# Transformer block: windowed attention, output projection and convolved gated feed-forward

A Trainium2 kernel in Tile, and a series of changes to it. Each change is traced through the code, then its result is given.

The kernel runs one transformer block on 1152 tokens, 1024 of a prompt and 128 of eight samples, and splits the fp32 operands of its projections into a high and a low float32r part so that three matmuls stand for one product. After the mixing phase, the output projection runs in three groups of three token tiles: `out_rows` accumulates in PSUM, `add_x` adds the residual, and `turn` normalises and transposes each tile into `HH` and `HL` and stores a copy in the DRAM tiles `xnd`. The feed-forward part runs two column pairs directly and the others as Strassen-like block products from the sums `T1` to `T4`, with a convolution and a gate, and stores its result in `md`. The down projection repeats the block scheme in eight PSUM accumulators `X` and `Y`, and `finish` normalises and stores the rows. Tile derives the semaphores from the recorded accesses, and a slot passes to its next tile only after all accesses of the earlier one.

## The inputs

The reference program's inputs, by name, type and shape:

~~~text
x_prompt: float32 [1, 1024, 1024]
x_sample: float32 [8, 16, 1024]
cache_attn_k: float32 [1, 8, 512, 8, 64]
cache_attn_v: float32 [1, 8, 512, 8, 64]
state_mix_conv: float32 [1, 8, 2, 512]
state_ffn_conv: float32 [1, 8, 2, 5632]
ln1: float32 [1, 1024]
w_in: float32 [1, 1024, 3072]
rel_table: float32 [1, 8, 257]
conv_w: float32 [1, 3, 512]
attn_g: float32 [1, 512]
conv_g: float32 [1, 512]
w_out: float32 [1, 1024, 1024]
ln2: float32 [1, 1024]
w_up: float32 [1, 1024, 5632]
fconv_w: float32 [1, 3, 5632]
fconv_b: float32 [1, 5632]
w_down: float32 [1, 2816, 1024]
final_norm: float32 [1024]
~~~

## The kernel

This version passes the check below. Parts that the changes do not touch are left out, as marked.

~~~python
from collections import deque
from contextlib import ExitStack
import numpy as np
import concourse.bass as bass
import concourse.tile as tile
from concourse import mybir
from concourse._compat import with_exitstack
F32 = mybir.dt.float32
R32 = mybir.dt.float32r
AF = mybir.ActivationFunctionType
ALU = mybir.AluOpType
P = 128
D = 1024
KT = 8
NB = 3
GT = 288
BT = 384
TOK = 1152
SEQ = 1024
NS = 8
TS = 16
NF = 22
PAIRS = 4
PAST = 512
NK = PAST + TS
EXT = 2 + SEQ + NS * (TS + 2)
CV = EXT - 2
EPS = 1e-6
NEG = -1e30
HT = TOK // 2
CH = HT // 2
NT = TOK // P
NCONV = 2
C_ID, C_ONE, C_IND, C_SM, C_SC, C_END = 0, 128, 129, 193, 197, 198
SFILL = (2, 1, 2, 1, 2, 1, 2, 1)
def PLAN(v, qk, mx):
    return [(v, 0, 9, 4), (qk, 1, 6, 14), (v, 1, 9, 22), (qk, 2, 6, 30), (mx, 0, 9, 40), (qk, 3, 6, 46), (mx, 1, 9, 62)]
def ext_parts(t, b):
    if b < 2:
        return [((0, BT), t[:, 2 + b * BT : 2 + (b + 1) * BT])]
    smp = t[:, 2 + SEQ :].rearrange("p (s w) -> p s w", w=TS + 2)
    return [((0, 256), t[:, 2 + 768 : 2 + SEQ]), ((256, 384), smp[:, :, 2 : TS + 2])]
def conv_parts(t, b):
    if b < 2:
        return [((0, BT), t[:, b * BT : (b + 1) * BT])]
    smp = t[:, 2 + SEQ : 2 + SEQ + NS * (TS + 2)].rearrange("p (s w) -> p s w", w=TS + 2)
    return [((0, 256), t[:, 768:SEQ]), ((256, 384), smp[:, :, 0:TS])]
def like(ap, ref):
    if len(ref.shape) == 3:
        return ap.rearrange("p (s t) -> p s t", t=TS)
    return ap
@with_exitstack
def body(ctx: ExitStack, tc: tile.TileContext, A: dict):
    nc = tc.nc
    PSUM = bass.MemoryType.PSUM
    act, vec, pool, pe, sync = nc.scalar, nc.vector, nc.gpsimd, nc.tensor, nc.sync
    cp = ctx.enter_context(tc.tile_pool(name="cp", bufs=1))
    dp = ctx.enter_context(tc.tile_pool(name="dp", bufs=1, space=bass.MemoryType.DRAM))
    early = ctx.enter_context(ExitStack())
    wp = early.enter_context(tc.tile_pool(name="wp", bufs=2))
    hp = early.enter_context(tc.tile_pool(name="hp", bufs=5))
    spst = ctx.enter_context(ExitStack())
    pa = spst.enter_context(tc.tile_pool(name="pa", bufs=4, space=PSUM))
    x2d = [dp.tile([P, D], F32, name=f"x2d{t}", tag=f"x2d{t}") for t in range(NT)]
    xnd = [dp.tile([P, 4, TOK], F32, name=f"xnd{n}", tag=f"xnd{n}") for n in range(2)]
    md = [dp.tile([P, TOK], F32, name=f"md{f}", tag=f"md{f}") for f in range(NF)]
    cst = cp.tile([P, C_END], F32, name="cst")
    vecs = cp.tile([P, 16], F32, name="vecs")
    cw = cp.tile([P, 4, 3], F32, name="cw")
    chist = cp.tile([P, 4, NS, 2], F32, name="chist")
    cpst = cp.tile([P, 4, 2], F32, name="cpst")
    RT = cp.tile([P, 9], F32, name="RT")
    ident = cst[:, C_ID : C_ID + P]
    selc = cst[:, C_SC : C_SC + 1]
    allone = cp.tile([P, 32], F32, name="allone")
# ... lines 76 to 79 left out
    def bank(name):
        return pa.tile([P, 512], F32, tag="a", name=name)
    def load_w(src, wh=None, wl=None, then=None):
        wr = wp.tile([P, 1024], F32, tag="wr", name="wr")
        if wh is None:
            wh = wp.tile([P, 1024], R32, tag="wh", name="wh")
            wl = wp.tile([P, 1024], R32, tag="wl", name="wl")
        for c in (slice(0, 512), slice(512, 1024)) if then else (slice(0, 1024),):
            sync.dma_start(wr[:, c], src[:, c])
            if then and c.start == 0:
                then()
            act.activation(wh[:, c], wr[:, c], AF.Copy)
            vec.tensor_tensor(wl[:, c], wr[:, c], wh[:, c].bitcast(F32), ALU.subtract)
        return wh, wl
    def mm3(ps, lh, ll, rh, rl, start, stop):
        pe.matmul(ps, lh, rh, start=start, stop=False)
        pe.matmul(ps, lh, rl, start=False, stop=False)
        pe.matmul(ps, ll, rh, start=False, stop=stop)
    def wide_mm3(ps, lh, ll, wh, wl, start, stop):
        for l, w, x, y in ((lh, wh, start, False), (lh, wl, False, False), (ll, wh, False, stop)):
            for n in range(2):
                pe.matmul(ps[n], l, w[:, 512 * n : 512 * n + 512], start=x, stop=y)
    def unit(w, H, L, b, ks=range(KT), ps=None):
        wh, wl = w
        ps = bank("pu")[:, :BT] if ps is None else ps
# ... lines 105 to 109 left out
    def rsqrt(tp, ve, out=None, npart=P, tag="h", width=BT, bufs=3):
        r = tp.tile([P, width], F32, tag=tag, name="rsr", bufs=bufs)[:npart, : ve.shape[1]]
        t = tp.tile([P, width], F32, tag=tag, name="rst", bufs=bufs)[:npart, : ve.shape[1]]
        act.activation(r, ve, AF.Sqrt)
        vec.reciprocal(r, r)
        vec.tensor_tensor(t, r, r, ALU.mult)
        vec.scalar_tensor_tensor(t, t, -0.5, ve, ALU.mult, ALU.mult)
        out = r if out is None else out
        vec.scalar_tensor_tensor(out, t, 1.5, r, ALU.add, ALU.mult)
        return out
    def rstd_of(tp, rows, weight, rt, bank):
# ... lines 121 to 124 left out
        ve = tp.tile([P, 9], F32, tag="rv", name="ve", bufs=3)[:, :n]
# ... lines 126 to 129 left out
        for lo in range(0, n, per):
            ps = bank("rb")
            for t in range(lo, lo + per):
                d = tp.tile([P, P], F32, tag="s", name="rd", bufs=4)
                vec.tensor_scalar(d, ident, 0.0, rt[:, t : t + 1], ALU.mult, ALU.add)
                pe.matmul(ps[:, (t - lo) * P : (t - lo + 1) * P], d, ident, start=True, stop=True)
            yield lo // per, ps[:, : per * P]
    def block_rstd(tp, part, sq, rt, bank):
        st = bank("st")
        n = part.shape[1]
# ... lines 140 to 147 left out
    XH = [hp.tile([P, 4, TOK], R32, tag="H", name=f"XH{i}") for i in range(2)]
    XL = [hp.tile([P, 4, TOK], R32, tag="H", name=f"XL{i}") for i in range(2)]
    def xh(k):
        return XH[k // 4][:, k % 4]
    def xl(k):
        return XL[k // 4][:, k % 4]
    AR = hp.tile([P, 4, TOK], F32, tag="H", name="AR")
    with ExitStack() as s2:
        p2a = s2.enter_context(tc.tile_pool(name="p2a", bufs=1))
        p2 = s2.enter_context(tc.tile_pool(name="p2", bufs=1))
        pst = spst.enter_context(tc.tile_pool(name="pst", bufs=1, space=PSUM))
        def big(dt=F32, name="t"):
            return p2.tile([P, EXT], dt, tag="t", name=name, bufs=4)
        def small(name, dt=F32):
            return p2.tile([P, BT], dt, tag="h", name=name, bufs=3)
        def scrap(name):
            return p2.tile([P, P], F32, tag="s", name=name, bufs=4)
        def half(name):
            return p2.tile([P, 9 * 256], F32, tag="V2", name=name, bufs=2)
        def x_tiles():
            return [p2a.tile([P, 2, BT], F32, tag="k4", name="xr", bufs=6) for _ in range(4)]
        def load_x(b, xr, qs=range(4)):
            for q in qs:
                sync.dma_start(xr[q], A["x"][b, :, 2 * q : 2 * q + 2])
            return xr
# ... lines 173 to 182 left out
        def rstd_x(b, xr):
            *_, ps = block_rstd(p2, small("rp"), lambda k: xr[k // 2][:, k % 2], RT[:, 3 * b : 3 * b + 3], wide)
            vec.tensor_copy(RB[:, b * BT : (b + 1) * BT], ps)
        def wide(name):
            return pst.tile([P, 1024], F32, tag="T" if name == "rs" else "S", name=name)
# ... lines 188 to 210 left out
        def norm_pair(kind, n):
            if kind == "a":
                srcs, gains = [AR[:, 2 * n + m] for m in range(2)], again
            else:
                srcs, gains = [ZH[n][:, m * TOK : (m + 1) * TOK] for m in range(2)], cgain
            defer(1, lambda: defer(3, group_norm(srcs, [gains[:, 2 * n + m : 2 * n + m + 1] for m in range(2)])))
        VH = {}
        def v_tile(hf, w, tt):
            ps = bank("pv")[:, :256]
            for k in range(KT):
# ... lines 221 to 226 left out
            act.activation(VH[hf][:, tt * 256 : (tt + 1) * 256], ps, AF.Copy, scale=RT[:, tt : tt + 1])
        def v_done(hf):
            v = VH[hf].rearrange("p (t c) -> p t c", t=9)
            pool.dma_start(A["vout"][:, :, hf * 256 : (hf + 1) * 256], v[:, 4:9])
            pool.tensor_copy(VS[:, hf * 256 : (hf + 1) * 256], v[:, 8])
        def v_half(hf):
            w = [load_w(A["wv"][hf, q]) for q in range(2)]
            VH[hf] = half(f"VH{hf}")
# ... lines 235 to 239 left out
        selr = p2.tile([P, 2, P], R32, name="selr")
        RB = p2.tile([P, TOK], F32, name="RB")
        NKt = p2.tile([P, PAIRS, P], F32, name="NKt")
        VS = p2.tile([P, 512], F32, name="VS")
        QK = {}
        def q_block(w, QF, b, ps=None):
            ps = unit(w, xh, xl, b) if ps is None else ps
            bs = slice(b * BT, (b + 1) * BT)
            vec.scalar_tensor_tensor(QF[:, bs], ps, 0.125, RB[:, bs], ALU.mult, ALU.mult)
        def k_block(w, KF, b, ps=None):
            ps = unit(w, xh, xl, b) if ps is None else ps
            bs = slice(b * BT, (b + 1) * BT)
            vec.tensor_tensor(KF[:, bs], ps, RB[:, bs], ALU.mult)
        def qk_done(g, QF, KF):
            pool.dma_start(A["kout"][g], KF[:, 512:TOK])
            pool.tensor_copy(AR[:, g, SEQ:TOK], QF[:, SEQ:TOK])
            pool.tensor_copy(NKt[:, g], KF[:, SEQ:TOK])
            QK[g] = QF, KF
        def project_qk(g):
            wq = load_w(A["win"][g])
            QF = big(name="QF")
# ... lines 261 to 264 left out
            KF = big(name="KF")
# ... lines 266 to 270 left out
        def stacks(QF, KF, hd):
            own = slice(64 * hd, 64 * hd + 64)
            oth = slice(64 - 64 * hd, 128 - 64 * hd)
            QS, KH, KL = (p2a.tile([P, SEQ], R32, tag="k4", name=n, bufs=6) for n in ("QS", "KH", "KL"))
# ... lines 275 to 281 left out
        def load_bias(h):
            bt = p2a.tile([P, 640], F32, tag="P", name="bt", bufs=6)
            sync.dma_start(bt, A["tab"][h])
            pool.memset(bt[0:64, 576:640], NEG)
            pool.memset(bt[64:128, 0:64], NEG)
            return bt
        def softmax(S, bias, n, halves):
            SC = p2a.tile([P, 640], F32, tag="P", name="SC", bufs=6)
            nl = p2.tile([P, 2], F32, tag="nl", name="nl", bufs=3)
# ... lines 291 to 304 left out
        def prompt_front(i, st, bt):
            QS, KH, KL = st
            kt0 = max(0, i - 4)
            n = (i - kt0 + 1) * P
            S = pst.tile([P, 1024], F32, tag="S", name="S")
# ... lines 310 to 318 left out
        def prompt_back(SC, n):
            T = pst.tile([P, 1024], F32, tag="T", name="T")
            for c in range(n):
                pe.transpose(T[:, c * P : (c + 1) * P], SC[:, c * P : (c + 1) * P], ident)
            act.activation(SC[:, : n * P], T[:, : n * P], AF.Copy)
        def prompt_pv(h, i, pt):
            O = bank("po")
# ... lines 326 to 339 left out
        def load_kc(g, j):
            KC = []
            for q in range(2):
                kc = p2a.tile([P, 2, NK], F32, tag="k4", name="KC", bufs=6)
# ... lines 344 to 349 left out
        def load_vc(g, j):
            VC = []
            for q in range(2):
                vc = p2a.tile([P, 2, 4, P], F32, tag="k4", name="VC", bufs=6)
# ... lines 354 to 357 left out
        def load_sb(g):
            SB = p2a.tile([P, 640], F32, tag="P", name="SB", bufs=6)
            for s in range(4):
                for hd in range(2):
                    r0 = 32 * s + 16 * hd
                    sync.dma_start(SB[r0 : r0 + 16, :NK], A["tab"][2 * g + hd, 0:TS, :NK])
            return SB
# ... lines 365 to 374 left out
        def sample_front(g, j, SB, KC, qb):
            np_ = scrap("NP").rearrange("p (s t) -> p s t", s=NS)
            pool.memset(np_, 0.0)
            S = pst.tile([P, 1024], F32, tag="S", name="S")
# ... lines 379 to 391 left out
        def sample_t(SC, np_):
            T = pst.tile([P, 1024], F32, tag="T", name="T")
            for c in range(4):
                pe.transpose(T[:, c * P : (c + 1) * P], SC[:, c * P : (c + 1) * P], ident)
            pe.transpose(T[:, 512:640], np_.rearrange("p s t -> p (s t)"), ident)
            act.activation(SC, T[:, :640], AF.Copy)
        def sample_pv(g, j, PT, l, VC):
            O = bank("pso")
# ... lines 400 to 419 left out
        ZH = {}
# ... lines 421 to 461 left out
        def defer(n, f):
            later.append([n, f])
# ... lines 464 to 476 left out
        def drain():
            while fillers:
                fill(1)
# ... lines 480 to 486 left out
        QF, KF = big(name="QF"), big(name="KF")
# ... lines 488 to 517 left out
        pair, prev = [], None
        def finish(prev):
            h, i, p = prev
            prompt_back(p[0], p[2])
            pair.append(p)
# ... lines 523 to 545 left out
        SB = {0: load_sb(0)}
        KC, VC = {order[0]: load_kc(*order[0])}, {order[0]: load_vc(*order[0])}
        QB = {order[0]: load_qb(*order[0])}
# ... lines 549 to 570 left out
        MH, ML = ([hp.tile([P, 4, TOK], R32, tag="H", name=n) for _ in range(2)] for n in ("MH", "ML"))
        def run_later():
            now, later[:] = [f for _, f in later], []
            for f in now:
                f()
        def mh(k):
            return MH[k // 4][:, k % 4]
        def ml(k):
            return ML[k // 4][:, k % 4]
        def split_m(k, parts=1):
            src = AR[:, k] if k < 4 else ZH[(k - 4) // 2][:, (k % 2) * TOK : (k % 2 + 1) * TOK]
            for p in range(parts):
                ps = slice(p * TOK // parts, (p + 1) * TOK // parts)
                act.activation(mh(k)[:, ps], src[:, ps], AF.Copy)
                (pool if k in (2, 3) else vec).tensor_tensor(ml(k)[:, ps], src[:, ps], mh(k)[:, ps].bitcast(F32), ALU.subtract)
        def wide2(name):
            t = wide(name)
            return [t[:, :512], t[:, 512:]]
# ... lines 589 to 591 left out
        acc = {0: wide2("rs"), 1: wide2("rb"), 2: [bank("po2"), bank("po2")]}
        def out_rows(k, ts, acc):
            wh, wl = wo[k]
            for t in ts:
                rows = slice(t * P, (t + 1) * P)
                wide_mm3(acc[t], mh(k)[:, rows], ml(k)[:, rows], wh, wl, k == 0, k == KT - 1)
        def group0(ks):
            for k in ks:
                if k + 1 < KT and k + 1 not in wo:
                    wo[k + 1] = load_w(A["wout"][k + 1])
                out_rows(k, (2, 0, 1), acc)
# ... lines 603 to 609 left out
        run_later()
        assert not later
        for k in (6, 7):
            split_m(k, 3)
        group0((6, 7))
        pool.dma_start(A["cpout"], cpst)
        pool.dma_start(A["csout"], chist)
    def tok_norm(tp, x, ss, t):
        sq = tp.tile([P, D], F32, tag="sq", name="sq")
        act.activation(sq, x, AF.Square, scale=D**-0.5, accum_out=ss[:, t : t + 1])
    def tok_rstd(tp, ss, lo, hi):
        ve = tp.tile([P, 9], F32, tag="rv", name="ve", bufs=6)[:, : hi - lo]
        vec.tensor_scalar(ve, ss[:, lo:hi], EPS, None, ALU.add)
        rsqrt(tp, ve, RT[:, lo:hi], tag="rv", width=9, bufs=6)
    HH, HL = MH, ML
    first = {}
    with ExitStack() as so:
        po = so.enter_context(tc.tile_pool(name="po", bufs=1, reuse_waits="tile"))
        lnb = po.tile([P, D], F32, name="lnb")
        ss = po.tile([P, NT], F32, name="ss")
        sync.dma_start(lnb, A["gains"][0])
        X2 = {}
        def load_xt(t):
            X2[t] = po.tile([P, D], F32, tag="x2", name="x2", bufs=4)
            sync.dma_start(X2[t], A["xt"][t])
        def add_x(t, ps):
            x2 = X2[t]
            for n in range(2):
                c = slice(512 * n, 512 * n + 512)
                vec.tensor_tensor(x2[:, c], ps[n], x2[:, c], ALU.add)
            tok_norm(po, x2, ss, t)
            pool.dma_start(x2d[t], x2)
        def turn(t):
            xn = po.tile([P, D], F32, tag="xn", name="xn", bufs=2)
            vec.scalar_tensor_tensor(xn, X2.pop(t), RT[:, t : t + 1], lnb, ALU.mult, ALU.mult)
            T = quad("T")
            for c in range(KT):
                pe.transpose(T[:, c * P : (c + 1) * P], xn[:, c * P : (c + 1) * P], ident)
            cols = slice(t * P, (t + 1) * P)
            for n in range(2):
                src = T[:, 512 * n : 512 * n + 512].rearrange("p (c t) -> p c t", c=4)
                hi, lo = HH[n][:, :, cols], HL[n][:, :, cols]
                raw = po.tile([P, 4, P], F32, tag="raw", name="raw", bufs=4)
                act.activation(raw, src, AF.Copy)
                act.activation(hi, raw, AF.Copy)
                vec.tensor_tensor(lo, raw, hi.bitcast(F32), ALU.subtract)
                sync.dma_start(xnd[n][:, :, cols], raw)
        for t in (2, 0, 1):
            load_xt(t)
        wo = {k: load_w(A["wout"][k]) for k in range(2)}
        for t in (2, 0, 1):
            add_x(t, acc[t])
        tok_rstd(po, ss, 0, 3)
        spst.close()
        pq = ctx.enter_context(tc.tile_pool(name="pq", bufs=4, space=PSUM, reuse_waits="tile"))
        def quad(name):
            return pq.tile([P, 1024], F32, tag="q", name=name)
        for g in (1, 2):
            ts = range(3 * g, 3 * g + 3)
            for k in range(KT):
                if k + 1 < KT and k + 1 not in wo:
                    wo[k + 1] = load_w(A["wout"][k + 1])
                if k == 0:
                    acc = {}
                    for t in ts:
                        q = quad("acc")
                        acc[t] = [q[:, :512], q[:, 512:]]
                out_rows(k, ts, acc)
                if k in (1, 3, 5):
                    turn(3 * g - 3 + k // 2)
                    load_xt(3 * g + k // 2)
            wo.clear()
            for n in (0, 1):
                if g == 1:
                    wo[n] = load_w(A["wout"][n])
                else:
                    first[n * NF] = load_w(A["wup"][n * NF])
            for t in ts:
                add_x(t, acc[t])
            tok_rstd(po, ss, 3 * g, 3 * g + 3)
        def up_unit(w, hf):
            wh, wl = w
            ps = quad("up")
            for n in range(2):
                bs = slice(hf * HT + n * CH, hf * HT + (n + 1) * CH)
                for k in range(KT):
                    c = slice(k * P, (k + 1) * P)
                    mm3(
                        ps[:, 512 * n : 512 * n + CH],
                        wh[:, c],
                        wl[:, c],
                        HH[k // 4][:, k % 4, bs],
                        HL[k // 4][:, k % 4, bs],
                        k == 0,
                        k == KT - 1,
                    )
            return ps
        ups = {}
        for n in (0, NF):
            ups[n] = up_unit(first[n], 0)
            if n == 0:
                turn(6)
        turn(7)
        turn(8)
    s3 = ctx.enter_context(ExitStack())
    p3 = s3.enter_context(tc.tile_pool(name="p3", bufs=1, reuse_waits="tile"))
    T1 = hp.tile([P, 8, HT], R32, tag="H", name="T1")
    T2, T3, T4 = (p3.tile([P, 8, HT], R32, tag=f"T{n}", name=f"T{n}") for n in (2, 3, 4))
    l1 = p3.tile([P, 1024], R32, name="l1")
    fhist = p3.tile([P, 2 * NF, NS, 2], F32, name="fhist")
    fpst = p3.tile([P, 2 * NF, 2], F32, name="fpst")
    fw = p3.tile([P, 2 * NF, 4], F32, name="fw")
    sync.dma_start(fhist, A["fhist"])
    sync.dma_start(fw, A["fw"])
    def t_sums():
        for k in range(4):
            raw = []
            for tag, i, j in (("sa", 0, 0), ("sb", 0, 1), ("r1", 1, 0), ("r2", 1, 1)):
                r = p3.tile([P, HT], F32, tag=tag, name="raw")
                sync.dma_start(r, xnd[i][:, k, j * HT : (j + 1) * HT])
                raw.append(r)
            b11, b12, b21, b22 = raw
            vec.tensor_tensor(b11, b12, b11, ALU.subtract)
            vec.tensor_tensor(b12, b22, b12, ALU.subtract)
            vec.tensor_tensor(b22, b22, b11, ALU.subtract)
            vec.tensor_tensor(b21, b21, b22, ALU.subtract)
            for T, r in ((T1, b11), (T3, b12), (T2, b22), (T4, b21)):
                act.activation(T[:, k], r, AF.Copy)
                vec.tensor_tensor(T[:, 4 + k], r, T[:, k].bitcast(F32), ALU.subtract)
            yield
    def halves(t):
        return t.rearrange("p (a c) -> p a c", a=2)
    def evict(dst, ps, hf, plus=None):
        if hf == 0:
            parts = [(halves(dst[:, 2 : 2 + HT]), halves(ps)[:, :, :CH], plus and halves(plus))]
        else:
            smp = dst[:, 2 + SEQ :].rearrange("p (s w) -> p s w", w=TS + 2)[:, :, 2 : TS + 2]
            n = SEQ - HT - CH
            parts = [(dst[:, 2 + HT : 2 + HT + CH], ps[:, :CH], plus and plus[:, :CH])]
            parts.append((dst[:, 2 + HT + CH : 2 + SEQ], ps[:, 512 : 512 + n], plus and plus[:, CH : CH + n]))
            parts.append((smp, like(ps[:, 512 + n : 512 + CH], smp), plus and like(plus[:, CH + n :], smp)))
        for d, p, s in parts:
            if s is None:
                act.activation(d, p, AF.Copy)
            else:
                vec.tensor_tensor(d, p, s, ALU.add)
    def new_ext(n):
        ext = p3.tile([P, EXT], F32, tag="eg" if n < NF else "ev", name="ext")
        pool.memset(ext[:, 0:2], 0.0)
        smp = ext[:, 2 + SEQ :].rearrange("p (s w) -> p s w", w=TS + 2)
        pool.tensor_copy(smp[:, :, 0:2], fhist[:, n])
        return ext
    def conv(n, ext):
        smp = ext[:, 2 + SEQ :].rearrange("p (s w) -> p s w", w=TS + 2)
        pool.tensor_copy(fpst[:, n], ext[:, SEQ : SEQ + 2])
        pool.tensor_copy(fhist[:, n], smp[:, :, TS : TS + 2])
        cv = p3.tile([P, EXT], F32, tag="cg" if n < NF else "cv", name="cv")
        act.activation(cv[:, :CV], ext[:, 0:CV], AF.Identity, scale=fw[:, n, 0:1], bias=fw[:, n, 3:4])
        for i in (1, 2):
            vec.scalar_tensor_tensor(cv[:, :CV], ext[:, i : i + CV], fw[:, n, i : i + 1], cv[:, :CV], ALU.mult, ALU.add)
        if n < NF:
            act.activation(cv[:, :CV], cv[:, :CV], AF.Silu)
        return cv
    def gate(f, ga, va):
        vec.tensor_tensor(va[:, :SEQ], ga[:, :SEQ], va[:, :SEQ], ALU.mult)
        gs, vs = (
            t[:, 2 + SEQ : 2 + SEQ + NS * (TS + 2)].rearrange("p (s w) -> p s w", w=TS + 2)[:, :, 0:TS] for t in (ga, va)
        )
        ms = p3.tile([P, P], F32, tag="ms", name="ms")
        vec.tensor_tensor(ms.rearrange("p (s t) -> p s t", t=TS), gs, vs, ALU.mult)
        pool.dma_start(md[f][:, :SEQ], va[:, :SEQ])
        pool.dma_start(md[f][:, SEQ:], ms)
    SH = [HH[0][:, i, HT : HT + 512] for i in range(4)]
    SL = [HL[0][:, i, HT : HT + 512] for i in range(4)]
    class Pair:
        def __init__(self, f):
            self.f = f
            self.w1 = wp.tile([P, 1024], F32, tag="wr", name="w1")
            self.w2 = wp.tile([P, 1024], F32, tag="wh", name="w2")
# ... lines 789 to 792 left out
        def split1(self):
            self.h1 = wp.tile([P, 1024], R32, tag="wl", name="h1")
            act.activation(self.h1, self.w1, AF.Copy)
            vec.tensor_tensor(l1, self.w1, self.h1.bitcast(F32), ALU.subtract)
        def sums(self):
            self.r1, self.r2 = (p3.tile([P, HT], F32, tag=t, name=t)[:, :512] for t in ("r1", "r2"))
            vec.tensor_tensor(self.r1, self.a21, self.a22, ALU.add)
            vec.tensor_tensor(self.r2, self.r1, self.a11, ALU.subtract)
        def split_s(self, i):
            raw = self.r2 if i % 2 else self.r1
            if i == 2:
                vec.tensor_tensor(raw, self.a11, self.a21, ALU.subtract)
            if i == 3:
                vec.tensor_tensor(raw, self.a12, raw, ALU.subtract)
            act.activation(SH[i], raw, AF.Copy)
            vec.tensor_tensor(SL[i], raw, SH[i].bitcast(F32), ALU.subtract)
        def split22(self):
            w = wp.tile([P, 1024], R32, tag="wl", name="w22")
            self.h22, self.l22 = w[:, :512], w[:, 512:]
            act.activation(self.h22, self.a22, AF.Copy)
            vec.tensor_tensor(self.l22, self.a22, self.h22.bitcast(F32), ALU.subtract)
    def product(ps, ah, al, bh, bl, start):
        for n in range(2):
            for k in range(4):
                c = slice(k * P, (k + 1) * P)
                bs = slice(n * CH, (n + 1) * CH)
                dst = ps[:, 512 * n : 512 * n + CH]
                for m, (l, r) in enumerate(((ah, bh), (ah, bl), (al, bh))):
                    pe.matmul(
                        dst,
                        l[:, c],
                        r[:, k, bs],
                        start=start and k == 0 and m == 0,
                        stop=k == 3 and m == 2,
                        skip_group_check=True,
                    )
    def b(i, j):
        return HH[i][:, :, j * HT : (j + 1) * HT], HL[i][:, :, j * HT : (j + 1) * HT]
    def t(T):
        return T[:, :4], T[:, 4:]
    def snap(ps, tag):
        s = p3.tile([P, HT], F32, tag=tag, name="snap")
        act.activation(halves(s), halves(ps)[:, :, :CH], AF.Copy)
        return s
    tail = [None, None]
    early_d = []
    def d_rows(i, f):
        return md[f][:, 512 * i : 512 * i + 512]
    def d_cols(f, j):
        return A["wdn"][f][:, 512 * j : 512 * j + 512]
    def split(dst, raw):
        hi, lo = dst
        act.activation(hi, raw, AF.Copy)
        vec.tensor_tensor(lo, raw, hi.bitcast(F32), ALU.subtract)
        return dst
    class Early:
        def __init__(self, gs, pool_, tag, raw_tag, sample_tag):
            e = pool_.tile([P, 8, HT], R32, tag=tag, name="E").rearrange("p a b -> p (a b)")
            smp = p3.tile([P, HT], F32, tag=sample_tag, name="es")
            self.steps = []
            for n, g in enumerate(gs):
                f, o = NF // 2 + g, n * 2304
                raw = wp.tile([P, 1024], F32, tag=raw_tag, name="er")
                sync.dma_start(raw[:, :512], d_rows(0, f))
                sync.dma_start(raw[:, 512:], d_cols(f, 0))
                sync.dma_start(smp[:, n * P : (n + 1) * P], md[f][:, SEQ:])
                parts = []
                for src, w in ((raw[:, :512], 512), (raw[:, 512:], 512), (smp[:, n * P : (n + 1) * P], P)):
                    parts.append(((e[:, o : o + w], e[:, o + w : o + 2 * w]), src))
                    o += 2 * w
                self.steps.append(parts)
        def split(self):
            return [[split(dst, raw) for dst, raw in parts] for parts in self.steps]
    def fast_pair(p, nxt):
        a, ext = quad("A"), {}
        product(a, p.h1[:, :512], l1[:, :512], *b(0, 0), True)
        after, gate_prev = tail
        after()
        s1 = snap(a, "sa")
        bb = quad("B")
        product(bb, p.h1[:, 512:], l1[:, 512:], *b(1, 0), True)
        gate_prev()
        eg = new_ext(p.f)
        evict(eg, bb, 0, s1)
        if nxt:
            nxt.split1()
        product(a, SH[1], SL[1], *t(T2), False)
        s2 = snap(a, "sb")
        if nxt:
            nxt.sums()
            nxt.split_s(1)
        else:
            early_d.append(Early((0, 1), p3, "T2", "wr", "r1"))
        c = quad("C")
        product(c, SH[0], SL[0], *t(T1), True)
        s5 = snap(c, "sa")
        if nxt:
            nxt.split_s(0)
        else:
            early_d.append(Early((2, 3), hp, "H", "wh", "r2"))
        product(a, SH[2], SL[2], *t(T3), False)
        ev = new_ext(NF + p.f)
        evict(ev, a, 1, s5)
        if nxt:
# ... lines 897 to 901 left out
        else:
            early_d[0] = early_d[0].split()
        ga = conv(p.f, eg)
        if not nxt:
            early_d[1] = early_d[1].split()
        product(a, p.h22, p.l22, *t(T4), False)
        if nxt:
            nxt.split22()
        va = []
        def after():
            evict(ev, a, 0)
            va.append(conv(NF + p.f, ev))
        tail[:] = after, lambda: gate(p.f, ga, va[0])
    making = t_sums()
    p = None
    for f in range(NCONV):
        last = f == NCONV - 1
        ext = {n: new_ext(n) for n in (f, NF + f)}
        w = first if f == 0 else {n: load_w(A["wup"][n]) for n in (f, NF + f)}
        for hf in (1, 0) if last else (0, 1):
            for n in (f, NF + f):
                ps = ups[n] if (f, hf) == (0, 0) else up_unit(w[n], hf)
                evict(ext[n], ps, hf)
                if (f, hf, n) != (0, 0, 0):
                    next(making, None)
                if last and hf == 0:
                    if n == f:
                        p = Pair(NCONV)
# ... lines 930 to 935 left out
        if last:
            p.split_s(2)
            p.split_s(3)
            p.split22()
        va = conv(NF + f, ext[NF + f])
        gate(f, ga, va)
    tail[:] = lambda: None, lambda: None
    while p is not None:
        nxt = Pair(p.f + 1) if p.f + 1 < NF else None
        fast_pair(p, nxt)
        p = nxt
# ... lines 947 to 949 left out
    pool.dma_start(A["fsout"], fhist)
    s3.close()
    early.close()
    p4 = ctx.enter_context(tc.tile_pool(name="p4", bufs=1, reuse_waits="tile"))
    HF = NF // 2
    X, Y = ([quad(n) for _ in range(2)] for n in "XY")
    X, Y = ([q[n // 2][:, 512 * (n % 2) : 512 * (n % 2) + 512] for n in range(4)] for q in (X, Y))
    def flat(name="f"):
        return p4.tile([P, 512], F32, tag="f", name=name, bufs=80)
    def load(src, name="f"):
        t = flat(name)
        sync.dma_start(t, src)
        return t
    def parts(raw):
        return split([p4.tile([P, 512], R32, tag="w", name="w", bufs=16) for _ in range(2)], raw)
    def load_s(f):
        t = p4.tile([P, P], F32, tag="sr", name="sr", bufs=6)
        sync.dma_start(t, md[f][:, SEQ:])
        return t
    def parts_s(raw):
        t = p4.tile([P, 2 * P], R32, tag="sw", name="sw", bufs=4)
        return split((t[:, :P], t[:, P:]), raw)
    def rows(ps, a, b, start, stop):
        for m, (l, r) in enumerate(((a[0], b[0]), (a[0], b[1]), (a[1], b[0]))):
            pe.matmul(ps, l, r, start=start and m == 0, stop=stop and m == 2, skip_group_check=True)
    def d_product(ps, a, b, start, stop):
        for t in range(4):
            c = slice(t * P, (t + 1) * P)
            rows(ps[t], (a[0][:, c], a[1][:, c]), b, start, stop)
    def minus(out, a, b):
        vec.tensor_tensor(out, a, b, ALU.subtract)
    KEPT, YT = {}, {}
    def step_p2(g):
        f = HF + g
        first = g == 0
        last = g == HF - 1
        def fetch():
            return load(d_rows(0, f)), load(d_cols(f, 0)), load_s(f)
        def make(raw):
            return parts(raw[0]), parts(raw[1]), parts_s(raw[2])
        def run(ops):
            a, b, s = ops
            d_product(X, a, b, first, last)
            rows(Y[3], s, b, first, last)
            if last:
                YT["sL"] = flat("y")
                act.activation(YT["sL"], Y[3], AF.Copy)
                for t in range(4):
                    YT[t, 0] = flat("y")
                    act.activation(YT[t, 0], X[t], AF.Copy)
        return fetch, make, run
    def step_p1(g):
        first = g == 0
        last = g == HF - 1
        def fetch():
            KEPT["b11", g] = load(d_cols(g, 0), "b11")
            KEPT["a11", g] = load(d_rows(0, g), "a11")
            return load_s(g)
        def make(raw):
            return parts(KEPT["a11", g]), parts(KEPT["b11", g]), parts_s(raw)
        def run(ops):
            a, b, s = ops
            d_product(Y, a, b, first, last)
            rows(X[0], s, b, first, last)
            if last:
                vec.tensor_tensor(YT["sL"], X[0], YT["sL"], ALU.add)
                for t in range(4):
                    vec.tensor_tensor(YT[t, 0], Y[t], YT[t, 0], ALU.add)
        return fetch, make, run
    def step_p5(g):
        def fetch():
            for n, src in (("a21", d_rows(1, g)), ("a22", d_rows(1, HF + g)), ("b12", d_cols(g, 1)), ("b22", d_cols(HF + g, 1))):
                KEPT[n, g] = load(src, n)
        def make(_):
            s1, t1 = flat("s1"), flat("t1")
            vec.tensor_tensor(s1, KEPT["a21", g], KEPT["a22", g], ALU.add)
            minus(t1, KEPT["b12", g], KEPT["b11", g])
            KEPT["s1", g], KEPT["t1", g] = s1, t1
            return parts(s1), parts(t1)
        def run(ops):
            d_product(X, *ops, g == 0, g == HF - 1)
            if g == HF - 1:
                for t in range(4):
                    YT[4 + t, 1] = flat("y")
                    act.activation(YT[4 + t, 1], X[t], AF.Copy)
        return fetch, make, run
    def step_p6(g):
        def make(_):
            s2, t2 = KEPT.pop(("a22", g)), KEPT.pop(("b11", g))
            minus(s2, KEPT.pop(("s1", g)), KEPT.pop(("a11", g)))
            minus(t2, KEPT.pop(("b22", g)), KEPT.pop(("t1", g)))
            KEPT["s2", g], KEPT["t2", g] = s2, t2
            return parts(s2), parts(t2)
        def run(ops):
            d_product(Y, *ops, False, g == HF - 1)
            if g == HF - 1:
                for t in range(4):
                    YT[t, 1] = flat("y")
                    act.activation(YT[t, 1], Y[t], AF.Copy)
        return None, make, run
    def step_p7(g):
        def fetch():
            return load(d_rows(0, g)), load(d_cols(HF + g, 1))
        def make(raw):
            a, b = raw
            minus(a, a, KEPT.pop(("a21", g)))
            minus(b, b, KEPT.pop(("b12", g)))
            return parts(a), parts(b)
        def run(ops):
            d_product(Y, *ops, False, g == HF - 1)
            if g == HF - 1:
                for t in range(4):
                    vec.tensor_tensor(YT[4 + t, 1], Y[t], YT[4 + t, 1], ALU.add)
        return fetch, make, run
    def step_p4(g):
        def fetch():
            if g == 2:
                for t in range(4):
                    YT[4 + t, 0] = load(x2d[4 + t][:, :512], "y")
            return load(d_rows(1, HF + g)), load(d_cols(HF + g, 0))
        def make(raw):
            a, b = raw
            minus(b, b, KEPT.pop(("t2", g)))
            return parts(a), parts(b)
        def run(ops):
            d_product(Y, *ops, False, g == HF - 1)
            if 3 <= g < 7:
# ... lines 1077 to 1080 left out
        return fetch, make, run
    def step_p3(g):
        f = HF + g
        def fetch():
            if g == 6:
                YT["sR"] = load(x2d[8][:, 512:], "y")
            return load(d_rows(0, f)), load(d_cols(f, 1)), load_s(f)
        def make(raw):
            a, b, s = raw
            minus(a, a, KEPT.pop(("s2", g)))
            return parts(a), parts(b), parts_s(s)
        def run(ops):
            a, b, s = ops
            d_product(X, a, b, False, g == HF - 1)
# ... lines 1095 to 1106 left out
            if g == HF - 1:
                for t in range(4):
                    vec.tensor_tensor(YT[t, 1], X[t], YT[t, 1], ALU.add)
                    square(t, 1)
        return fetch, make, run
    def step_s(g):
        def fetch():
            return load(d_cols(g, 1)), load_s(g)
        def make(raw):
            return parts(raw[0]), parts_s(raw[1])
        def run(ops):
            b, s = ops
            rows(Y[0], s, b, False, g == HF - 1)
        return fetch, make, run
    fnb = p4.tile([P, D], F32, name="fnb")
    ss4 = p4.tile([P, NT, 2], F32, name="ss4")
    def tile_of(t):
        return 8 if t == "s" else t
    def add_x2(t, n):
        v = YT["sL"] if t == "s" else YT[t, n]
        x = load(x2d[tile_of(t)][:, 512 * n : 512 * n + 512])
        vec.tensor_tensor(v, v, x, ALU.add)
    def half_of(t, n):
        return YT["sR" if n else "sL"] if t == "s" else YT[t, n]
    def square(t, n):
        v = half_of(t, n)
        sq = p4.tile([P, 512], F32, tag="sq", name="sq")
        act.activation(sq, v, AF.Square, scale=D**-0.5, accum_out=ss4[:, tile_of(t), n : n + 1])
        if n == 0:
            vec.tensor_tensor(v, v, fnb[:, :512], ALU.mult)
    def finish(t):
        k = tile_of(t)
        ve = p4.tile([P, 9], F32, tag="rv", name="ve", bufs=9)[:, :1]
        vec.scalar_tensor_tensor(ve, ss4[:, k, 0:1], EPS, ss4[:, k, 1:2], ALU.add, ALU.add)
        rt = RT[:, k : k + 1]
        rsqrt(p4, ve, rt, tag="rv", width=9, bufs=9)
        left, right = half_of(t, 0), half_of(t, 1)
        vec.scalar_tensor_tensor(right, right, rt, fnb[:, 512:], ALU.mult, ALU.mult)
        act.activation(left, left, AF.Copy, scale=rt)
        sync.dma_start(A["y"][k][:, 512:], right)
        sync.dma_start(A["y"][k][:, :512], left)
    gs = range(HF)
    steps = [step_p2(g) for g in gs] + [step_p1(g) for g in gs]
    steps += [s(g) for g in gs for s in (step_p5, step_p6)]
    for s in (step_p7, step_p4, step_p3, step_s):
        steps += [s(g) for g in gs]
    raws, ops = {}, dict(enumerate(o for e in early_d for o in e))
    n_early = len(ops)
    def fetch(i):
        if n_early <= i < len(steps) and i not in raws:
            raws[i] = steps[i][0]() if steps[i][0] else None
    def make(i):
        if n_early <= i < len(steps):
            ops[i] = steps[i][1](raws.pop(i))
    for i in range(4):
        fetch(i)
    for i, step in enumerate(steps):
        if i == n_early:
            sync.dma_start(fnb, A["gains"][1])
        fetch(i + 4)
        if i + 2 not in ops:
            make(i + 2)
        step[2](ops.pop(i))
    for t in range(4):
        finish(t)
    vec.tensor_tensor(YT["sR"], Y[0], YT["sR"], ALU.add)
    square("s", 1)
    finish("s")
def kernel(**inputs):
    import concourse.bacc as bacc
    from concourse.bass_utils import run_bass_kernel_spmd
    i = {k: np.asarray(v) for k, v in inputs.items()}
    f32 = np.float32
    xs = np.concatenate([i["x_prompt"][0], i["x_sample"].reshape(NS * TS, D)], axis=0)
    cols = np.concatenate([np.arange(0, 1024), np.arange(1536, 3072)])
    def col_tiles(w):
        return w.reshape(KT, P, -1, P).transpose(2, 1, 0, 3).reshape(-1, P, KT * P)
    cst = np.zeros((P, C_END), f32)
    r = np.arange(P)
# ... lines 1186 to 1195 left out
    def feat(v):
        return v.reshape(-1, P).T
# ... lines 1198 to 1206 left out
    ins = {
        "x": xs.reshape(NB, BT, KT, P).transpose(0, 3, 2, 1),
        "win": col_tiles(i["w_in"][0][:, cols]),
        "wv": wv,
        "wout": i["w_out"][0].reshape(KT, P, D),
        "xt": xs.reshape(NT, P, D),
        "gains": np.broadcast_to(np.stack([i["ln2"][0], i["final_norm"]])[:, None], (2, P, D)),
# ... lines 1214 to 1237 left out
    A = {}
    for k, v in ins.items():
        A[k] = nc.dram_tensor("in_" + k, v.shape, mybir.dt.from_np(v.dtype), kind="ExternalInput").ap()
    for k, s in outs.items():
        A[k] = nc.dram_tensor("out_" + k, s, F32, kind="ExternalOutput").ap()
# ... lines 1243 to 1265 left out
~~~

## The check

Each version is built for the chip and then run in the instruction-level simulator with its race detector on. The run must end, and the outputs must be finite and agree with the reference within bounds. A version can fail by a data race (a PSUM bank conflict among them), a semaphore race, a deadlock, NaN or inf, wrong values, a read of memory that it has not written, or a refusal by the build. The simulator fills memory that was never written with NaN and refuses most reads of bytes that still belong to an earlier tile. Tile gives a tile its slot at its first write; tiles of one tag take their slots in the order in which the code first writes them, while other ready work may be reordered; a deadlock over slots is found when the kernel is built.

## Change 1, to the kernel above

~~~diff
--- before.py
+++ after.py
@@ -649,7 +649,7 @@
             for n in range(2):
                 src = T[:, 512 * n : 512 * n + 512].rearrange("p (c t) -> p c t", c=4)
                 hi, lo = HH[n][:, :, cols], HL[n][:, :, cols]
-                raw = po.tile([P, 4, P], F32, tag="raw", name="raw", bufs=4)
+                raw = po.tile([P, 4, P], F32, tag="raw", name="raw", bufs=3)
                 act.activation(raw, src, AF.Copy)
                 act.activation(hi, raw, AF.Copy)
                 vec.tensor_tensor(lo, raw, hi.bitcast(F32), ALU.subtract)
~~~

The change lowers the slot count of the tag "raw" in turn from four to three. Two things are to be checked: whether a "raw" slot is rewritten only after both of its copies, the subtraction and the DMA into xnd have finished with it, and whether the order of first writes to "raw" lets every turn obtain its two tiles without a circular wait.

A "raw" tile has one writer, `act.activation(raw, src, AF.Copy)`, and three readers: the activation into `hi`, the subtraction into `lo` and `sync.dma_start(xnd[n][:, :, cols], raw)`. All four accesses are recorded, and the slot's release depends on each of them. For the DMA that means its completion count, which, as the Trainium skill (DMA: Bandwidth & Descriptors) states, is what shows that the data has landed. A new writer therefore cannot overtake the store.

Nine calls of `turn` first write eighteen "raw" tiles, two per call. With three slots, the second tile of `turn(1)` is the fourth and needs a slot back from the three before it.

The readers of a "raw" tile need only that tile, its own `hi`, and columns of token tile `t`, which `out_rows` finished reading in an earlier group. None needs a later "raw" tile. The quad `T` is freed by its two copies into "raw", which in turn wait on older "raw" tiles. Every wait points backwards in the code, so no circle closes; only some overlap is given up.

Verdict: it passes the check.

Result: the version passed the check.

## Change 2, on top of change 1

~~~diff
--- before.py
+++ after.py
@@ -31,6 +31,7 @@
 CH = HT // 2
 NT = TOK // P
 NCONV = 2
+EARLY = 6 * P - HT
 C_ID, C_ONE, C_IND, C_SM, C_SC, C_END = 0, 128, 129, 193, 197, 198
 SFILL = (2, 1, 2, 1, 2, 1, 2, 1)
 def PLAN(v, qk, mx):
@@ -615,7 +616,7 @@
         pool.dma_start(A["cpout"], cpst)
         pool.dma_start(A["csout"], chist)
     def tok_norm(tp, x, ss, t):
-        sq = tp.tile([P, D], F32, tag="sq", name="sq")
+        sq = tp.tile([P, D], F32, tag="xn", name="sq", bufs=2)
         act.activation(sq, x, AF.Square, scale=D**-0.5, accum_out=ss[:, t : t + 1])
     def tok_rstd(tp, ss, lo, hi):
         ve = tp.tile([P, 9], F32, tag="rv", name="ve", bufs=6)[:, : hi - lo]
@@ -623,6 +624,24 @@
         rsqrt(tp, ve, RT[:, lo:hi], tag="rv", width=9, bufs=6)
     HH, HL = MH, ML
     first = {}
+    s3 = ctx.enter_context(ExitStack())
+    pt = s3.enter_context(tc.tile_pool(name="pt", bufs=1, reuse_waits="tile"))
+    T1 = hp.tile([P, 8, HT], R32, tag="H", name="T1")
+    T2, T3, T4 = (pt.tile([P, 8, HT], R32, tag=f"T{n}", name=f"T{n}") for n in (2, 3, 4))
+    def t_sums(raws, c):
+        for k in range(4):
+            raw = raws()
+            for r, (i, j) in zip(raw, ((0, 0), (0, 1), (1, 0), (1, 1))):
+                sync.dma_start(r, xnd[i][:, k, j * HT + c.start : j * HT + c.stop])
+            b11, b12, b21, b22 = raw
+            vec.tensor_tensor(b11, b12, b11, ALU.subtract)
+            vec.tensor_tensor(b12, b22, b12, ALU.subtract)
+            vec.tensor_tensor(b22, b22, b11, ALU.subtract)
+            vec.tensor_tensor(b21, b21, b22, ALU.subtract)
+            for T, r in ((T1, b11), (T3, b12), (T2, b22), (T4, b21)):
+                act.activation(T[:, k, c], r, AF.Copy)
+                vec.tensor_tensor(T[:, 4 + k, c], r, T[:, k, c].bitcast(F32), ALU.subtract)
+            yield
     with ExitStack() as so:
         po = so.enter_context(tc.tile_pool(name="po", bufs=1, reuse_waits="tile"))
         lnb = po.tile([P, D], F32, name="lnb")
@@ -664,6 +683,9 @@
         pq = ctx.enter_context(tc.tile_pool(name="pq", bufs=4, space=PSUM, reuse_waits="tile"))
         def quad(name):
             return pq.tile([P, 1024], F32, tag="q", name=name)
+        def strips():
+            return [po.tile([P, EARLY], F32, name="strip", tag=f"strip{n}") for n in range(4)]
+        making = t_sums(strips, slice(0, EARLY))
         for g in (1, 2):
             ts = range(3 * g, 3 * g + 3)
             for k in range(KT):
@@ -675,9 +697,11 @@
                         q = quad("acc")
                         acc[t] = [q[:, :512], q[:, 512:]]
                 out_rows(k, ts, acc)
-                if k in (1, 3, 5):
-                    turn(3 * g - 3 + k // 2)
-                    load_xt(3 * g + k // 2)
+                if k in (1, 2, 3):
+                    turn(3 * g - 4 + k)
+                    load_xt(3 * g - 1 + k)
+                if g == 2 and k > 3:
+                    next(making)
             wo.clear()
             for n in (0, 1):
                 if g == 1:
@@ -687,56 +711,31 @@
             for t in ts:
                 add_x(t, acc[t])
             tok_rstd(po, ss, 3 * g, 3 * g + 3)
+        def up_chunk(ps, w, hf, n):
+            wh, wl = w
+            bs = slice(hf * HT + n * CH, hf * HT + (n + 1) * CH)
+            for k in range(KT):
+                c = slice(k * P, (k + 1) * P)
+                h, l = HH[k // 4][:, k % 4, bs], HL[k // 4][:, k % 4, bs]
+                mm3(ps[:, 512 * n : 512 * n + CH], wh[:, c], wl[:, c], h, l, k == 0, k == KT - 1)
         def up_unit(w, hf):
-            wh, wl = w
             ps = quad("up")
             for n in range(2):
-                bs = slice(hf * HT + n * CH, hf * HT + (n + 1) * CH)
-                for k in range(KT):
-                    c = slice(k * P, (k + 1) * P)
-                    mm3(
-                        ps[:, 512 * n : 512 * n + CH],
-                        wh[:, c],
-                        wl[:, c],
-                        HH[k // 4][:, k % 4, bs],
-                        HL[k // 4][:, k % 4, bs],
-                        k == 0,
-                        k == KT - 1,
-                    )
+                up_chunk(ps, w, hf, n)
             return ps
-        ups = {}
-        for n in (0, NF):
-            ups[n] = up_unit(first[n], 0)
-            if n == 0:
-                turn(6)
+        ups = {0: up_unit(first[0], 0), NF: quad("up")}
+        turn(6)
+        up_chunk(ups[NF], first[NF], 0, 0)
         turn(7)
         turn(8)
-    s3 = ctx.enter_context(ExitStack())
+        up_chunk(ups[NF], first[NF], 0, 1)
     p3 = s3.enter_context(tc.tile_pool(name="p3", bufs=1, reuse_waits="tile"))
-    T1 = hp.tile([P, 8, HT], R32, tag="H", name="T1")
-    T2, T3, T4 = (p3.tile([P, 8, HT], R32, tag=f"T{n}", name=f"T{n}") for n in (2, 3, 4))
     l1 = p3.tile([P, 1024], R32, name="l1")
     fhist = p3.tile([P, 2 * NF, NS, 2], F32, name="fhist")
     fpst = p3.tile([P, 2 * NF, 2], F32, name="fpst")
     fw = p3.tile([P, 2 * NF, 4], F32, name="fw")
     sync.dma_start(fhist, A["fhist"])
     sync.dma_start(fw, A["fw"])
-    def t_sums():
-        for k in range(4):
-            raw = []
-            for tag, i, j in (("sa", 0, 0), ("sb", 0, 1), ("r1", 1, 0), ("r2", 1, 1)):
-                r = p3.tile([P, HT], F32, tag=tag, name="raw")
-                sync.dma_start(r, xnd[i][:, k, j * HT : (j + 1) * HT])
-                raw.append(r)
-            b11, b12, b21, b22 = raw
-            vec.tensor_tensor(b11, b12, b11, ALU.subtract)
-            vec.tensor_tensor(b12, b22, b12, ALU.subtract)
-            vec.tensor_tensor(b22, b22, b11, ALU.subtract)
-            vec.tensor_tensor(b21, b21, b22, ALU.subtract)
-            for T, r in ((T1, b11), (T3, b12), (T2, b22), (T4, b21)):
-                act.activation(T[:, k], r, AF.Copy)
-                vec.tensor_tensor(T[:, 4 + k], r, T[:, k].bitcast(F32), ALU.subtract)
-            yield
     def halves(t):
         return t.rearrange("p (a c) -> p a c", a=2)
     def evict(dst, ps, hf, plus=None):
@@ -882,7 +881,7 @@
             nxt.sums()
             nxt.split_s(1)
         else:
-            early_d.append(Early((0, 1), p3, "T2", "wr", "r1"))
+            early_d.append(Early((0, 1), pt, "T2", "wr", "r1"))
         c = quad("C")
         product(c, SH[0], SL[0], *t(T1), True)
         s5 = snap(c, "sa")
@@ -912,7 +911,9 @@
             evict(ev, a, 0)
             va.append(conv(NF + p.f, ev))
         tail[:] = after, lambda: gate(p.f, ga, va[0])
-    making = t_sums()
+    def quarters():
+        return [p3.tile([P, HT], F32, tag=t, name="raw")[:, EARLY:] for t in ("sa", "sb", "r1", "r2")]
+    making = t_sums(quarters, slice(EARLY, HT))
     p = None
     for f in range(NCONV):
         last = f == NCONV - 1
~~~

The change computes the first EARLY columns of T1 to T4 during row group 2, shifts turn and load_xt, splits the up chunks and gives sq the tag "xn". Two things are to be checked: whether every xnd column that t_sums reads has been written by an earlier turn, and whether T1's "H" slot and the shared "xn" slots are free of readers at each new tile's first write.

`EARLY` is 6 * 128 - 576 = 192. The first `t_sums` loads columns 0 to 191, from tiles 0 and 1, and 576 to 767, from tiles 4 and 5. `turn(0)` and `turn(1)` run in group 1; in group 2, `turn(3 * g - 4 + k)` gives tiles 3, 4 and 5 at `k` of 1, 2 and 3. `next(making)` runs at `k` of 4 to 7, four times for four yields. The second generator, over `slice(EARLY, HT)`, starts after `turn(8)`. Each load is traced after the stores that it reads, so it waits for their completion.

"H" has five slots. `MH` and `ML` hold four; `T1` takes the fifth, and `XH`, `XL` and `AR` have no access left once every `mh(k)` and `ml(k)` is made, which group 0 already needed.

In "xn" the first writes alternate: three `sq`, three `xn`, and so on. A `sq` has no reader after its Square. An `xn` is read only by eight transposes, traced before the next tile's write. Each slot wait thus points to earlier work, and both tags hold. `pt` now stands open beside `po`; the tiles printed come to about 207 KiB per partition, within the about 208 KiB that the Trainium skill (SBUF — State Buffer) gives as usable.

Verdict: it passes the check.

Result: the version passed the check.

## Change 3, on top of change 2

~~~diff
--- before.py
+++ after.py
@@ -697,9 +697,9 @@
                         q = quad("acc")
                         acc[t] = [q[:, :512], q[:, 512:]]
                 out_rows(k, ts, acc)
-                if k in (1, 2, 3):
-                    turn(3 * g - 4 + k)
-                    load_xt(3 * g - 1 + k)
+                if k in (1, 3, 5):
+                    turn(3 * g - 3 + k // 2)
+                    load_xt(3 * g + k // 2)
                 if g == 2 and k > 3:
                     next(making)
             wo.clear()
~~~

The change moves the turn and load_xt calls from k of 1, 2 and 3 to k of 1, 3 and 5, leaving next(making) where it is. Two things are to be checked: whether each load_xt finds a free "x2" slot among the four, and whether all columns of xnd that each next(making) loads have been written by turn calls that precede it.

`load_xt` runs right after a `turn` that popped an "x2" tile. In group 2 three tiles stand before `turn(3)`; after it two are left, and `load_xt(6)` makes three. The same count returns after tiles 7 and 8, so the four slots always include a free one, and the loads hold.

`next(making)` still runs at `k` of 4 to 7 in group 2. `EARLY` is 192, so its second load, with `j` of 1, covers columns 576 to 767: 576 to 639 belong to tile 4, and 640 to 767 are the whole of tile 5. The turns now fall as `turn(3)` at `k` of 1, `turn(4)` at 3 and `turn(5)` at 5.

The first `next(making)`, at `k` of 4, comes before `turn(5)`. Its DMA from `xnd[0][:, 0, 576:768]` reads 128 columns that no instruction has written. Dependencies follow the traced order, so the later store waits for this load, not the reverse. The load meets the fill of unwritten memory, NaN, there, and the strip would carry it into the sums for `T1` to `T4`.

Verdict: it produces NaN or inf.

Result: the version produced NaN or inf.

~~~text
NonfiniteError: xnd0_78 has 16384 nan elements, 66.66666666666666%
~~~

## Change 4, on top of change 2

~~~diff
--- before.py
+++ after.py
@@ -710,7 +710,10 @@
                     first[n * NF] = load_w(A["wup"][n * NF])
             for t in ts:
                 add_x(t, acc[t])
-            tok_rstd(po, ss, 3 * g, 3 * g + 3)
+                if g == 2:
+                    tok_rstd(po, ss, t, t + 1)
+            if g == 1:
+                tok_rstd(po, ss, 3, 6)
         def up_chunk(ps, w, hf, n):
             wh, wl = w
             bs = slice(hf * HT + n * CH, hf * HT + (n + 1) * CH)
@@ -724,10 +727,9 @@
                 up_chunk(ps, w, hf, n)
             return ps
         ups = {0: up_unit(first[0], 0), NF: quad("up")}
-        turn(6)
         up_chunk(ups[NF], first[NF], 0, 0)
-        turn(7)
-        turn(8)
+        for t in ts:
+            turn(t)
         up_chunk(ups[NF], first[NF], 0, 1)
     p3 = s3.enter_context(tc.tile_pool(name="p3", bufs=1, reuse_waits="tile"))
     l1 = p3.tile([P, 1024], R32, name="l1")
~~~

The change computes the last group's tok_rstd one token tile at a time and places turn for tiles 6, 7 and 8 between the two chunks of ups[NF]. Two things are to be checked: whether the six "rv" slots serve the successive tok_rstd calls without a circular wait, and whether the "q" slots needed by the turns can be released while ups[0] and ups[NF] are held.

One `tok_rstd` call first writes three "rv" tiles: `ve`, then `r` through the Sqrt, then `t`. The calls now cover 0 to 3, 3 to 6, then 6, 7 and 8 singly: five calls, fifteen tiles, six slots. Every reader of the three is inside the same call, ending with the `scalar_tensor_tensor` into `RT`. For its slots a third call waits only for earlier calls, and its `ss` column comes from the `add_x` just before it. No circle arises.

"q" has four slots. The group's three accumulators are freed by the `add_x` calls. `ups[0]` and `ups[NF]` then hold two slots until they are evicted, and the other two serve `T` of tiles 6, 7 and 8. A `T` is freed by its two copies into "raw", which need neither `ups` tile, so the third `T` can follow the first.

Each quad spans two PSUM banks, and the second chunk starts its own bank, so the transposes between the chunks disturb no sum. The chunks read columns 0 to 575 of `HH`; these turns write 768 to 1151. After the loop `ts` is still `range(6, 9)`, so exactly the three pending tiles are turned.

Verdict: it passes the check.

Result: the version passed the check.

## Change 5, to the kernel above

~~~diff
--- before.py
+++ after.py
@@ -615,7 +615,7 @@
         pool.dma_start(A["cpout"], cpst)
         pool.dma_start(A["csout"], chist)
     def tok_norm(tp, x, ss, t):
-        sq = tp.tile([P, D], F32, tag="sq", name="sq")
+        sq = tp.tile([P, D], F32, tag="xn", name="sq", bufs=2)
         act.activation(sq, x, AF.Square, scale=D**-0.5, accum_out=ss[:, t : t + 1])
     def tok_rstd(tp, ss, lo, hi):
         ve = tp.tile([P, 9], F32, tag="rv", name="ve", bufs=6)[:, : hi - lo]
~~~

The change gives sq in tok_norm the tag "xn" with two slots, which it then shares with xn in turn. Two things are to be checked: whether an "xn" slot is rewritten only after the transposes of the xn tile that held it have finished, and whether the order in which sq and xn are first written lets each slot be released without a circular wait.

An `xn` tile is written by one `vec.scalar_tensor_tensor` and read by eight `pe.transpose` calls; a `sq` tile is written by one Square activation and read by nothing, since the sum goes to `ss` through `accum_out`. The slot's release depends on every recorded access, so a tile that follows an `xn` waits until its eighth transpose has completed. Both have shape `[P, D]` in F32, so each fits the slot fully.

The first writes run `sq` 2, 0, 1, then `xn` 0, 1, 2, then `sq` 3, 4, 5, and so on through `xn` 8: eighteen tiles on two slots. `xn` 0 follows the Square of a finished `add_x`. `xn` 2 waits for the transposes of `xn` 0, and `sq` 3 for those of `xn` 1, which are traced at `k` of 3, ahead of `add_x(3)`.

Those transposes need a "q" slot for `T`. The three accumulators leave one, and two copies into "raw" free it; neither copy needs a later `sq` or `xn`. All waits lead to earlier code, so every slot comes back.

Verdict: it passes the check.

Result: the version passed the check.

## Change 6, on top of change 2

~~~diff
--- before.py
+++ after.py
@@ -1147,9 +1147,9 @@
         sync.dma_start(A["y"][k][:, 512:], right)
         sync.dma_start(A["y"][k][:, :512], left)
     gs = range(HF)
-    steps = [step_p2(g) for g in gs] + [step_p1(g) for g in gs]
+    steps = [step_p2(g) for g in gs] + [s(g) for g in gs for s in (step_s, step_p1)]
     steps += [s(g) for g in gs for s in (step_p5, step_p6)]
-    for s in (step_p7, step_p4, step_p3, step_s):
+    for s in (step_p7, step_p4, step_p3):
         steps += [s(g) for g in gs]
     raws, ops = {}, dict(enumerate(o for e in early_d for o in e))
     n_early = len(ops)
@@ -1159,20 +1159,15 @@
     def make(i):
         if n_early <= i < len(steps):
             ops[i] = steps[i][1](raws.pop(i))
-    for i in range(4):
+    for i in range(6):
         fetch(i)
     for i, step in enumerate(steps):
         if i == n_early:
             sync.dma_start(fnb, A["gains"][1])
-        fetch(i + 4)
-        if i + 2 not in ops:
-            make(i + 2)
+        fetch(i + 6)
+        if i + 3 not in ops:
+            make(i + 3)
         step[2](ops.pop(i))
-    for t in range(4):
-        finish(t)
-    vec.tensor_tensor(YT["sR"], Y[0], YT["sR"], ALU.add)
-    square("s", 1)
-    finish("s")
 def kernel(**inputs):
     import concourse.bacc as bacc
     from concourse.bass_utils import run_bass_kernel_spmd
~~~

The change interleaves step_s with step_p1, lengthens the fetch and make lookahead to six and three, and removes the closing finish calls and the addition of Y[0] into YT["sR"]. Two things are to be checked: whether Y[0] holds only the products its reader expects at each read, and whether every token tile of A["y"] is completed and stored by the remaining code.

`Y` is two quads: `Y[0]` lies in the first, `Y[3]` in the second. Steps 0 to 10, `step_p2`, write `X` and `Y[3]` and leave the first quad untouched. Step 11 is now `step_s(0)`, whose `rows(Y[0], s, b, False, g == HF - 1)` starts no group. By the Trainium skill (PSUM — Partial Sum Buffer), such a matmul adds to the old data wherever the written-bit is set.

`X` and the second quad of `Y` fill three of the four "q" slots. The first quad enters a slot used before by quads such as `a = quad("A")` in `fast_pair`, with bits set. Its first matmul therefore reads bytes of an earlier tile. A chip would err as well: `step_p1(0)` starts `Y[0]` anew, losing `step_s(0)`, and ten later `step_s` products mix sample rows into token tile 0.

`step_p3(10)` ends with `square(t, 1)` for tiles 0 to 3, and no line after it calls `finish`, so their normalised rows of `A["y"]` are not stored. That lies past the last step; the read at step 11 comes first.

Verdict: it reads memory that it has not written, or goes out of bounds.

Result: the version read memory that it had not written, or went out of bounds.

~~~text
RuntimeError: Attempt to read data for psum tensor Y_11239 (id: 405) accessed memory that's potentially conflicting with
  - A_10963 (line 685, id: 400)
~~~
